# A change to a kernel

A Trainium2 kernel in Tile for eight cores. Each change is traced through the code before it is run; then its result is given, and at the end why.

## The inputs

From the reference program:

~~~python
D_MODEL = 2048
BATCH = 1
SEQ = 1024
DEPTH = 1
CHUNK = 64
Q_BLOCK = 128
GROUP_W = 512
D_MIX = 4 * GROUP_W
EPS = 1e-6
NEG = -1e30
GMLP_BLOCK = 128
A_GROUPS = 4
A_GDIM = GROUP_W // A_GROUPS
B_HEADS = 8
B_HDIM = GROUP_W // B_HEADS
IDX_HEADS = 8
IDX_DIM = 64
TOPK_MAX = 256
T5_BUCKETS = 32
T5_MAX_DIST = 128
C_HEADS = 4
C_NOPE = 128
C_ROPE = 64
C_VDIM = GROUP_W // C_HEADS
C_QK = C_NOPE + C_ROPE
Q_LORA = 384
KV_LORA = 128
ROPE_BASE = 10000.0
D_HEADS = 8
D_HDIM = GROUP_W // D_HEADS
D_LEFT_CHUNKS = 8
D_BAND = (D_LEFT_CHUNKS + 1) * CHUNK
REL_CLIP = 128
IN_SIZES = (
    GROUP_W, GROUP_W, GROUP_W,
    GROUP_W, B_HDIM, B_HDIM, IDX_HEADS * IDX_DIM, IDX_DIM, IDX_HEADS, GROUP_W,
    Q_LORA, KV_LORA, C_ROPE, GROUP_W,
    GROUP_W, GROUP_W, GROUP_W, GROUP_W,
)
IN_COLS = sum(IN_SIZES)
kernel_name = "chunk_causal_hybrid_head_groups"
_first_inputs = setup_float32
_narrow_inputs = setup_float32
~~~

The reference program's inputs, by name, type and shape, before any split over the cores:

~~~text
x: bfloat16 [1, 1024, 2048]
t5_bias: bfloat16 [32, 8]
norm_g: bfloat16 [1, 2048]
w_in: bfloat16 [1, 2048, 6408]
a_v_gain: bfloat16 [1, 512]
a_ws: bfloat16 [1, 4, 128, 128]
a_bs: bfloat16 [1, 4, 128]
b_q_gain: bfloat16 [1, 64]
b_k_gain: bfloat16 [1, 64]
c_qa_gain: bfloat16 [1, 384]
c_kva_gain: bfloat16 [1, 128]
c_w_qb: bfloat16 [1, 384, 768]
c_w_kvb: bfloat16 [1, 128, 1024]
c_q_gain: bfloat16 [1, 192]
c_k_gain: bfloat16 [1, 192]
d_q_gain: bfloat16 [1, 64]
d_k_gain: bfloat16 [1, 64]
d_rel_bias: bfloat16 [1, 257, 8]
w_out: bfloat16 [1, 2048, 2048]
~~~

## The kernel

This version passes the check below.

~~~python
import math
import numpy as np
import ml_dtypes
import concourse.bass as bass
import concourse.tile as tile
from concourse import mybir
from concourse.replica_groups import get_cc_xor_peer_info
BF = mybir.dt.bfloat16
F32 = mybir.dt.float32
HF = mybir.dt.float16
I16 = mybir.dt.int16
ALU = mybir.AluOpType
ACTF = mybir.ActivationFunctionType
AX = mybir.AxisListType
G = [list(range(8))]
NEG = -1e30
EPS = 1e-6
P = 128
S = 1024
NT = 8
KT = 16
def input_shard_spec():
    hd = ("core_a", "core_b")
    al = ("core_a", "core_b", "hbm")
    return {
        "a_v_gain": (None, al),
        "a_ws": (None, hd, None, None),
        "a_bs": (None, hd, None),
        "c_w_qb": (None, None, hd),
        "c_w_kvb": (None, None, hd),
        "d_rel_bias": (None, None, al),
    }
def _bf(a):
    return np.asarray(a, dtype=np.float32).astype(ml_dtypes.bfloat16)
def _t5_bucket(rel):
    nb, max_exact = 16, 8
    ret = np.where(rel > 0, nb, 0)
    n = np.abs(rel)
    nf = np.maximum(n, 1).astype(np.float32)
    large = max_exact + (
        np.log(nf / np.float32(max_exact)) / np.float32(math.log(128 / max_exact)) * np.float32(nb - max_exact)
    ).astype(np.int32)
    large = np.minimum(large, nb - 1)
    return ret + np.where(n < max_exact, n, large)
def _consts():
    c = {}
    c["ident"] = _bf(np.eye(128))
    c["flip"] = _bf(np.eye(128)[::-1])
    m = np.arange(384)
    rel = m - 255
    ob = np.zeros((32, 384))
    ob[_t5_bucket(rel), m] = 1
    c["onehot_t5"] = _bf(ob)
    idx = np.minimum(383 - m, 256)
    od = np.zeros((3, 128, 384))
    od[idx // 128, idx % 128, m] = 1
    c["onehot_rel"] = _bf(od)
    inv = 10000.0 ** (-np.arange(0, 64, 2, dtype=np.float32) / np.float32(64))
    ang = np.arange(S, dtype=np.float32)[:, None] * inv[None, :].astype(np.float32)
    c["cs"] = np.stack([np.cos(ang), np.sin(ang)], axis=1).astype(np.float16)
    adm = np.zeros((8, 8), np.float32)
    for i in range(8):
        for s in range(7):
            adm[i, s] = 0.0 if s >= 7 - i else NEG
    c["adm"] = adm
    dm = np.zeros((128, 128), np.float32)
    dm[:64, 64:] = NEG
    full = np.full((128, 128), NEG, np.float32)
    z = np.zeros((128, 128), np.float32)
    c["cmask"] = _bf(np.stack([np.concatenate([dm, full], 1), np.concatenate([z, dm], 1)]))
    hi = np.zeros((1, 128))
    hi[:, 64:] = 1
    ng = np.full((1, 128), NEG)
    on = np.ones((1, 128))
    c["rows"] = _bf(np.concatenate([hi, ng, on], 1))
    return c
def kernel(tc, ins, outs):
    nc = tc.nc
    x = ins["x"][0]
    w_in = ins["w_in"][0]
    w_out = ins["w_out"][0]
    out = outs[0][0]
    cst = {k: nc.inline_tensor(v, name="k_" + k) for k, v in _consts().items()}
    pid = nc.partition_id()
    par = pid % 2
    from contextlib import ExitStack
    with ExitStack() as es:
        pool = es.enter_context(tc.tile_pool(name="sb", bufs=1))
        work = es.enter_context(tc.tile_pool(name="wk", bufs=2))
        psS = es.enter_context(tc.tile_pool(name="psS", bufs=2, space=bass.MemoryType.PSUM))
        psT = es.enter_context(tc.tile_pool(name="psT", bufs=2, space=bass.MemoryType.PSUM))
        psO = es.enter_context(tc.tile_pool(name="psO", bufs=2, space=bass.MemoryType.PSUM))
        dram = es.enter_context(tc.tile_pool(name="dr", bufs=1, space=bass.MemoryType.DRAM))
        OWNER = {
            "E1ar": ("s13", 3200), "HZr": ("s13", 2048),
            "E1c": ("s14", 1152), "vn": ("s14", 1024),
            "E1cr": ("s0", 9216), "yT": ("s0", 9216),
            "kv2": ("s1", 4096), "dT0": ("s1", 4096),
            "ikw2": ("s2", 2304), "yCr": ("s2", 2304),
            "IQ": ("s3", 2048), "ckT": ("s3", 2048),
            "ikd": ("s4", 2048), "ck1": ("s4", 2048),
            "ikT": ("s5", 2048), "ck0": ("s5", 2048),
            "diag": ("s6", 2048), "kbT": ("s6", 2048),
            "scb": ("s7", 2048), "qbT": ("s7", 2048),
            "iqc": ("s8", 1024), "yD": ("s8", 1024),
            "iqT": ("s9", 1024), "yDr": ("s9", 1024),
            "od": ("s10", 3072), "cko": ("s10", 3072),
            "HZ": ("s11", 4096), "xo2": ("s11", 4096),
            "cqT": ("s12", 3072), "fin": ("s12", 4096),
        }
        SLOT = {}
        for nm_, (sl, by) in OWNER.items():
            SLOT[sl] = max(SLOT.get(sl, 0), by)
        def shaped(v, shape):
            v = v[0:shape[0], 0:int(np.prod(shape[1:]))]
            if len(shape) == 3:
                v = v.rearrange("p (a b) -> p a b", b=shape[2])
            elif len(shape) == 4:
                v = v.rearrange("p (a b c) -> p a b c", b=shape[2], c=shape[3])
            return v
        def T(name, shape, dt=BF):
            if name not in OWNER:
                return pool.tile(shape, dt, name=name)
            sl = OWNER[name][0]
            t_ = pool.tile([P, SLOT[sl] // 2], BF, name=name, tag="slot_" + sl)
            return shaped(t_[:] if dt == BF else t_[:].bitcast(dt), shape)
        def SQ(name, shape, dt=BF):
            t_ = work.tile([P, 2560], BF, name=name, tag="sq", bufs=3)
            return shaped(t_[:] if dt == BF else t_[:].bitcast(dt), shape)
        def sT(name):
            return psS.tile([P, 1024], F32, name=name, tag="s")
        def tT(name, dt=BF):
            t_ = psT.tile([P, 1024], BF, name=name, tag="t")
            return t_[:] if dt == BF else t_[:].bitcast(dt)
        def oT(name):
            return psO.tile([P, 512], F32, name=name, tag="o")
        V, A, GP, PE, SY = nc.vector, nc.scalar, nc.gpsimd, nc.tensor, nc.sync
        def evac(eng, out_, in_):
            if eng is A:
                A.activation(out=out_, in_=in_, func=ACTF.Copy)
            else:
                eng.tensor_copy(out=out_, in_=in_)
        ph1 = tc.tile_pool(name="ph1", bufs=1)
        p1 = ph1.__enter__()
        W1 = p1.tile([P, KT, 225], BF, name="W1")
        W2 = p1.tile([P, KT, 576], BF, name="W2")
        xT = p1.tile([P, KT, S], BF, name="xT")
        def wcols(dst, off, step, n):
            SY.dma_start(out=dst, in_=w_in[:, bass.ds(pid * step + off, n)].rearrange("(k p) c -> p k c", p=P))
        def xload(t):
            SY.dma_start_transpose(out=xT[:, :, t * 256:(t + 1) * 256], in_=x[t * 256:(t + 1) * 256, :])
        def w2load(j):
            wcols(W2[:, :, j * 64:(j + 1) * 64], W2OFF[j], 64, 64)
        W2OFF = [4360, 4872, 5384, 0, 512, 1024, 5896, 2760, 3848]
        ident = T("ident", [P, P])
        SY.dma_start(out=ident[:], in_=cst["ident"][:, :])
        gnr = T("gnr", [KT, P])
        SY.dma_start(out=gnr[:], in_=ins["norm_g"][0].rearrange("(k p) -> k p", p=P))
        wcols(W1[:, :, 0:16], 2048, 16, 16)
        wcols(W1[:, :, 16:25], 2688, 9, 9)
        wcols(W1[:, :, 25:89], 2176, 64, 64)
        wcols(W1[:, :, 89:153], 1536, 64, 64)
        wcols(W1[:, :, 153:225], 3272, 72, 72)
        xload(0)
        xload(1)
        xload(2)
        xload(3)
        for j in range(9):
            w2load(j)
        flip = T("flip", [P, P])
        SY.dma_start(out=flip[:], in_=cst["flip"][:, :])
        ob = T("ob", [32, 384])
        SY.dma_start(out=ob[:], in_=cst["onehot_t5"][:, :])
        od = T("od", [P, 3, 384])
        SY.dma_start(out=od, in_=cst["onehot_rel"][:, :, :].rearrange("a p m -> p a m"))
        t5 = T("t5", [32, 8])
        SY.dma_start(out=t5[:], in_=ins["t5_bias"][:, :])
        farb = T("farb", [P, 8])
        SY.dma_start(out=farb[:], in_=ins["t5_bias"][15:16, :].partition_broadcast(P))
        rb = T("rb", [P, 3])
        SY.dma_start(out=rb[:, 0:2], in_=ins["d_rel_bias"][0, 0:256, :].rearrange("(a p) o -> p (a o)", p=P), allow_slow_non_contiguous=True)
        SY.dma_start(out=rb[0:1, 2:3], in_=ins["d_rel_bias"][0, 256:257, :])
        cmask = T("cmask", [P, 256])
        SY.dma_start(out=cmask[:], in_=cst["cmask"][bass.ds(par, 1), :, :].rearrange("a p m -> p (a m)"))
        rows = T("rows", [1, 384])
        SY.dma_start(out=rows[:], in_=cst["rows"][:, :])
        aws = T("aws", [P, P])
        SY.dma_start(out=aws[:], in_=ins["a_ws"][0, 0])
        abs_ = T("abs", [P, 1])
        SY.dma_start(out=abs_[:], in_=ins["a_bs"][0].rearrange("a p -> p a"), allow_slow_non_contiguous=True)
        admt = T("admt", [P, 8], F32)
        SY.dma_start(out=admt[:], in_=cst["adm"][bass.ds(pid, 1), :].partition_broadcast(P))
        gains = {}
        for nm, n in (("b_q_gain", 64), ("b_k_gain", 64), ("d_q_gain", 64), ("d_k_gain", 64), ("a_v_gain", 64), ("c_q_gain", 192), ("c_k_gain", 192)):
            g = T("g_" + nm, [P, n])
            SY.dma_start(out=g[:], in_=ins[nm][0:1, :].partition_broadcast(P))
            gains[nm] = g
        cs = T("cs", [P, NT, 2, 32], HF)
        SY.dma_start(out=cs[:], in_=cst["cs"][:, :, :].rearrange("(t p) a f -> p t a f", p=P))
        wqb = T("wqb", [P, 3, 192])
        SY.dma_start(out=wqb[:], in_=ins["c_w_qb"][0].rearrange("(k p) c -> p k c", p=P))
        wkvb = T("wkvb", [P, 256])
        SY.dma_start(out=wkvb[:], in_=ins["c_w_kvb"][0])
        qag = T("qag", [P, 3])
        SY.dma_start(out=qag[:], in_=ins["c_qa_gain"][0].rearrange("(k p) -> p k", p=P), allow_slow_non_contiguous=True)
        kvag = T("kvag", [P, 1])
        SY.dma_start(out=kvag[:], in_=ins["c_kva_gain"][0].rearrange("(k p) -> p k", p=P), allow_slow_non_contiguous=True)
        mhalf = T("mhalf", [P, 32], F32)
        GP.memset(mhalf[:], -0.5)
        def rstd_of(name, ss, n, scale, post=None):
            v = T(name + "_v", [P, n], F32)
            V.tensor_scalar(out=v[:], in0=ss, scalar1=scale, scalar2=EPS, op0=ALU.mult, op1=ALU.add)
            r = T(name + "_r", [P, n], F32)
            GP.tensor_tensor(out=r[:], in0=v[:], in1=mhalf[:, 0:n], op=ALU.pow)
            if post is not None:
                V.tensor_scalar(out=r[:], in0=r[:], scalar1=post, scalar2=None, op0=ALU.mult)
            return r
        def exchange(moves):
            with tc.collective(replica_groups=G, shared_outs=[m[0] for m in moves], sems=len(moves)) as cc:
                incs = []
                for i, (dst, src, pat, a2a) in enumerate(moves):
                    kw = {"rearrange": pat} if a2a else {"repeat": pat}
                    incs.append(cc.remote_dma_broadcast_einops(dst, src, remote_sem=cc.sems[i], **kw))
                for i, m in enumerate(moves):
                    cc.wait_inc(cc.sems[i], incs[i], acquire=[m[0]])
        AG = "R p f -> S p R f"
        AA = "R p S f -> S p R f"
        sched = es.enter_context(tc.manual_schedule(engines={mybir.EngineType.PE, mybir.EngineType.DVE, mybir.EngineType.Activation, mybir.EngineType.Pool}))
        gps = tT("gnT")
        PE.transpose(gps[:, 0:KT], gnr[:], ident[0:KT, 0:KT])
        gnf = T("gnf", [P, KT], F32)
        V.tensor_copy(out=gnf[:], in_=gps[:, 0:KT])
        gn64 = T("gn64", [P, KT], F32)
        V.tensor_scalar(out=gn64[:], in0=gnf[:], scalar1=64.0, scalar2=None, op0=ALU.mult)
        ident16 = T("ident16", [P, P], HF)
        V.tensor_copy(out=ident16[:], in_=ident[:])
        W1h = W1[:].bitcast(HF)
        for k in range(KT):
            if k % 3 < 2:
                V.tensor_scalar(out=W1h[:, k, :], in0=W1[:, k, :], scalar1=gn64[:, k:k + 1], scalar2=None, op0=ALU.mult)
            else:
                A.activation(out=W1h[:, k, :], in_=W1[:, k, :], func=ACTF.Copy, scale=gn64[:, k:k + 1])
        def fold2(lo, hi, k, eng):
            if eng is A:
                A.activation(out=W2[:, k, lo:hi], in_=W2[:, k, lo:hi], func=ACTF.Copy, scale=gnf[:, k:k + 1])
            else:
                eng.tensor_scalar(out=W2[:, k, lo:hi], in0=W2[:, k, lo:hi], scalar1=gnf[:, k:k + 1], scalar2=None, op0=ALU.mult)
        E1a = T("E1a", [P, NT, 25], HF)
        E1c = T("E1c", [P, NT, 72], HF)
        IQ = T("IQ", [P, NT, 128], HF)
        ones = T("ones", [P, 1])
        GP.memset(ones[:], 1.0)
        xr = T("xr", [P, 8], F32)
        xr1 = T("xr1", [P, 8], F32)
        xrh = T("xrh", [P, 8], F32)
        xv = T("xv", [P, 8], F32)
        def xsquares(c):
            u = slice(c * 256, (c + 1) * 256)
            sa, sb = SQ("xsa", [P, 6, 256]), SQ("xsb", [P, 10, 256])
            A.activation(out=sa, in_=xT[:, 0:6, u], func=ACTF.Square)
            V.tensor_tensor(out=sb, in0=xT[:, 6:16, u], in1=xT[:, 6:16, u], op=ALU.mult)
            return sa, sb
        def xstats(c, sq_):
            w = slice(2 * c, 2 * c + 2)
            ps_ = tT("xs", F32)
            for t_ in range(2):
                for k_ in range(16):
                    q_ = sq_[0][:, k_] if k_ < 6 else sq_[1][:, k_ - 6]
                    PE.matmul(ps_[:, t_:t_ + 1], lhsT=q_[:, t_ * P:(t_ + 1) * P], rhs=ones[:], start=(k_ == 0), stop=(k_ == 15))
            V.tensor_scalar(out=xv[:, w], in0=ps_[:, 0:2], scalar1=1.0 / 2048, scalar2=EPS, op0=ALU.mult, op1=ALU.add)
            GP.tensor_tensor(out=xr[:, w], in0=xv[:, w], in1=mhalf[:, 0:2], op=ALU.pow)
            V.tensor_scalar(out=xr1[:, w], in0=xr[:, w], scalar1=1.0 / 64, scalar2=None, op0=ALU.mult)
            V.tensor_scalar(out=xrh[:, w], in0=xr[:, w], scalar1=0.5, scalar2=None, op0=ALU.mult)
        def pass1(c, where):
            for i in range(2):
                t = 2 * c + i
                ps = where[i]
                for k in range(KT):
                    PE.matmul(ps[:, 0:225], lhsT=xT[:, k, t * P:(t + 1) * P], rhs=W1h[:, k, :], start=(k == 0), stop=(k == KT - 1))
        def pass1_out(c, where):
            for i in range(2):
                t = 2 * c + i
                ps = where[i]
                for dst, lo, hi in ((IQ[:, t, :], 25, 153), (E1a[:, t, :], 0, 25), (E1c[:, t, :], 153, 225)):
                    if i:
                        A.activation(out=dst, in_=ps[:, lo:hi], func=ACTF.Copy, scale=xr1[:, t:t + 1])
                    else:
                        V.tensor_scalar(out=dst, in0=ps[:, lo:hi], scalar1=xr1[:, t:t + 1], scalar2=None, op0=ALU.mult)
        def banks(c):
            if c == 2:
                return [oT("p1"), oT("p1")]
            ps = sT("p1")
            return [ps[:, 0:512], ps[:, 512:1024]]
        sa = [xsquares(0)]
        w = []
        for c in range(4):
            w.append(banks(c))
            pass1(c, w[c])
            if c < 3:
                sa.append(xsquares(c + 1))
            xstats(c, sa[c])
            pass1_out(c, w[c])
        E1ar = T("E1ar", [P, 8, NT * 25], HF)
        E1cr = T("E1cr", [P, 8, NT * 72], HF)
        IQr = T("IQr", [P, 8, 128], HF)
        exchange([
            (E1ar, E1a[:].rearrange("p t c -> p (t c)"), AG, False),
            (IQr[:], IQ, AA, True),
            (E1cr, E1c.rearrange("p t c -> p (t c)"), AG, False),
        ])
        E1v = E1ar.rearrange("p r (t c) -> p r t c", c=25)
        E1w = E1cr.rearrange("p r (t c) -> p r t c", c=72)
        for k in range(KT):
            fold2(0, 320, k, A if k % 3 == 2 else V)
        gb = dram.tile([8, 384], BF, name="gb")
        gd = dram.tile([1, 384], BF, name="gd")
        gbs = T("gbs", [8, 384])
        gds = T("gds", [1, 384])
        HB = T("HB", [P, 8, 256])
        HD = T("HD", [P, 256])
        farD = T("farD", [1, 384])
        def bias_tables():
            ps = tT("tb", F32)
            PE.matmul(ps[0:8, 0:384], lhsT=t5[:], rhs=ob[:], start=True, stop=True)
            A.activation(out=gbs[:], in_=ps[0:8, 0:384], func=ACTF.Copy)
            SY.dma_start(out=gb[:], in_=gbs[:])
            ps = tT("td", F32)
            for a in range(3):
                n = P if a < 2 else 1
                PE.matmul(ps[0:1, 0:384], lhsT=rb[0:n, a:a + 1], rhs=od[0:n, a, :], start=(a == 0), stop=(a == 2))
            A.activation(out=gds[:], in_=ps[0:1, 0:384], func=ACTF.Copy)
            SY.dma_start(out=gd[:], in_=gds[:])
            gbt = gb[:]
            SY.dma_start(out=HB[:], in_=bass.AP(tensor=gbt.tensor, offset=gbt.offset, ap=[[1, P], [384, 8], [1, 256]]))
            gdt = gd[:]
            SY.dma_start(out=HD[:], in_=bass.AP(tensor=gdt.tensor, offset=gdt.offset, ap=[[1, P], [1, 256]]))
            A.activation(out=farD[:], in_=gds[0:1, 0:1].to_broadcast([1, 384]), func=ACTF.Copy)
        HQ = T("HQ", [P, NT, 192])
        UV = T("UV", [P, NT, 128])
        dsr = T("dsr", [P, NT, 2], F32)
        aj = T("aj", [P, 192])
        def pass2a(t):
            ps = oT("p2")
            for k in range(KT):
                PE.matmul(ps[:, 0:320], lhsT=xT[:, k, t * P:(t + 1) * P], rhs=W2[:, k, 0:320], start=(k == 0), stop=(k == KT - 1))
            A.activation(out=HQ[:, t, :], in_=ps[:, 0:192], func=ACTF.Copy, scale=xr[:, t:t + 1])
            for a in range(2):
                A.activation(out=aj[:, 0:64], in_=ps[:, a * 64:(a + 1) * 64], func=ACTF.Square, scale=xr[:, t:t + 1], accum_out=dsr[:, t, a:a + 1])
            A.activation(out=UV[:, t, :], in_=ps[:, 192:320], func=ACTF.Gelu_apprx_tanh, scale=xr[:, t:t + 1])
        HZ = T("HZ", [P, 2, NT, 128])
        def pass2b(t):
            ps = oT("p3")
            for k in range(KT):
                PE.matmul(ps[:, 0:256], lhsT=xT[:, k, t * P:(t + 1) * P], rhs=W2[:, k, 320:576], start=(k == 0), stop=(k == KT - 1))
            A.activation(out=HZ[:, :, t, :], in_=ps[:, 0:256].rearrange("p (a c) -> p a c", a=2), func=ACTF.Copy, scale=xrh[:, t:t + 1])
        pass2a(0)
        pass2a(1)
        pass2a(2)
        cq = T("cq", [P, 4, 384], HF)
        cqv = E1w.rearrange("p r (j a) c -> p j a r c", a=2)
        GP.tensor_copy(out=cq[:, :, 0:360].rearrange("p j (r c) -> p j r c", c=72), in_=cqv[:, :, bass.ds(par, 1), 0:5, :].rearrange("p j a r c -> p (j a) r c"))
        GP.tensor_copy(out=cq[:, :, 360:384], in_=cqv[:, :, bass.ds(par, 1), 5, 0:24].rearrange("p j a c -> p (j a) c"))
        ckv = T("ckv", [P, NT, 128], HF)
        GP.tensor_copy(out=ckv[:, :, 0:48], in_=E1w[:, 5, :, 24:72])
        GP.tensor_copy(out=ckv[:, :, 48:120], in_=E1w[:, 6, :, :])
        GP.tensor_copy(out=ckv[:, :, 120:128], in_=E1w[:, 7, :, 0:8])
        kr = T("kr", [P, NT, 64], HF)
        GP.tensor_copy(out=kr[:], in_=E1w[:, 7, :, 8:72])
        kv2 = T("kv2", [P, 16, 128], HF)
        src = E1v[:, :, :, 0:16].rearrange("p r t c -> p t r c")
        for d in range(2):
            GP.tensor_copy(out=kv2[:, d * 8:(d + 1) * 8, :].rearrange("p t (r c) -> p t r c", c=16), in_=src)
        kvr = T("kvr", [P, NT, 128], HF)
        GP.tensor_copy(out=kvr[:], in_=kv2[:, bass.ds(pid + 1, 8), :])
        csq = T("csq", [P, 4, 2, 32], HF)
        GP.tensor_copy(out=csq[:], in_=cs[:].rearrange("p (j a) b f -> p j a b f", a=2)[:, :, bass.ds(par, 1), :, :].rearrange("p j a b f -> p (j a) b f"))
        def sumsq(name, src_, n, d):
            sq = SQ(name + "_sq", [P, n, d])
            V.tensor_tensor(out=sq, in0=src_, in1=src_, op=ALU.mult)
            ss = T(name + "_ss", [P, n], F32)
            V.tensor_reduce(out=ss[:], in_=sq, axis=AX.X, op=ALU.add)
            return ss
        def rope(dst, src_, n, cos, sin, name):
            t1 = work.tile([P, NT, 2, 32], HF, name=name + "_t1", tag="rp")[:, 0:n]
            t2 = work.tile([P, NT, 2, 32], HF, name=name + "_t2", tag="rp")[:, 0:n]
            s4 = src_.rearrange("p n (a f) -> p n a f", a=2)
            d4 = dst.rearrange("p n (a f) -> p n a f", a=2)
            GP.tensor_tensor(out=t1, in0=s4, in1=cos.unsqueeze(2).to_broadcast([P, n, 2, 32]), op=ALU.mult)
            GP.tensor_tensor(out=t2, in0=s4, in1=sin.unsqueeze(2).to_broadcast([P, n, 2, 32]), op=ALU.mult)
            GP.tensor_tensor(out=d4[:, :, 0, :], in0=t1[:, :, 0, :], in1=t2[:, :, 1, :], op=ALU.subtract)
            GP.tensor_tensor(out=d4[:, :, 1, :], in0=t2[:, :, 0, :], in1=t1[:, :, 1, :], op=ALU.add)
        ikw2 = T("ikw2", [P, 16, 72], HF)
        src = E1v[:, :, :, 16:25].rearrange("p r t c -> p t r c")
        for d in range(2):
            V.tensor_copy(out=ikw2[:, d * 8:(d + 1) * 8, :].rearrange("p t (r c) -> p t r c", c=9), in_=src)
        ikd = T("ikd", [P, NT, 2, 64], HF)
        for d in range(2):
            V.tensor_copy(out=ikd[:, :, d, :], in_=ikw2[:, bass.ds(pid + 1, 8), 0:64])
        iw = T("iw", [P, 8], F32)
        V.tensor_scalar(out=iw[:], in0=ikw2[:, bass.ds(pid, 1), 64:72].rearrange("p a c -> p (a c)"), scalar1=(8 ** -0.5) * 0.125, scalar2=None, op0=ALU.mult)
        cqs = sumsq("cq", cq[:], 4, 384)
        cqr = rstd_of("cqr", cqs[:], 4, 1.0 / 384)
        cks = sumsq("ck", ckv[:], NT, 128)
        ckr = rstd_of("ckr", cks[:], 8, 1.0 / 128)
        iqc = T("iqc", [P, 8, 64], HF)
        A.activation(out=iqc, in_=IQr[:, :, 0:64], func=ACTF.Copy)
        ps = tT("ikTp", HF)
        for s in range(8):
            PE.transpose(ps[:, s * P:(s + 1) * P], ikd[:, s].rearrange("p a c -> p (a c)"), ident16[:])
        ikT = T("ikT", [P, S], HF)
        V.tensor_copy(out=ikT, in_=ps)
        ps = tT("iqTp", HF)
        for h in range(4):
            PE.transpose(ps[:, h * P:(h + 1) * P], iqc[:, 2 * h:2 * h + 2].rearrange("p a c -> p (a c)"), ident16[:])
        iqT = T("iqT", [P, 4, P], HF)
        V.tensor_copy(out=iqT.rearrange("p a c -> p (a c)"), in_=ps[:, 0:512])
        krs_ = sumsq("kr", kr[:], NT, 64)
        kss = sumsq("bk", kvr[:, :, 0:64], NT, 64)
        kbr = rstd_of("kbr", kss[:], 8, 1.0 / 64)
        qss = sumsq("bq", IQr[:, :, 64:128], NT, 64)
        qbr = rstd_of("qbr", qss[:], 8, 1.0 / 64)
        krg = T("krg", [P, NT, 64], HF)
        krr = kr[:]
        for k in range(3, KT, 4):
            fold2(320, 576, k, GP)
        GP.tensor_tensor(out=krg[:], in0=kr[:], in1=gains["c_k_gain"][:, 128:192].unsqueeze(1).to_broadcast([P, NT, 64]), op=ALU.mult)
        rope(krr, krg[:], NT, cs[:, :, 0, :], cs[:, :, 1, :], "kr")
        gqb = T("gqb", [P, 64], F32)
        V.scalar_tensor_tensor(out=gqb[:], in0=gains["b_q_gain"][:], scalar=0.125, in1=gains["b_k_gain"][:], op0=ALU.mult, op1=ALU.mult)
        kb = T("kb", [P, NT, 65])
        qb = T("qb", [P, NT, 65])
        GP.tensor_tensor(out=kb[:, :, 0:64], in0=kvr[:, :, 0:64], in1=kbr[:].unsqueeze(2).to_broadcast([P, NT, 64]), op=ALU.mult)
        GP.memset(kb[:, 0:6, 64:65], 1.0)
        GP.memset(kb[:, 6:8, 64:65], 0.0)
        GP.tensor_tensor(out=qb[:, :, 0:64], in0=IQr[:, :, 64:128], in1=qbr[:].unsqueeze(2).to_broadcast([P, NT, 64]), op=ALU.mult)
        GP.tensor_tensor(out=qb[:, :, 0:64], in0=qb[:, :, 0:64], in1=gqb[:].unsqueeze(1).to_broadcast([P, NT, 64]), op=ALU.mult)
        GP.tensor_copy(out=qb[:, :, 64], in_=farb[:])
        gqk = T("gqk", [P, 192], F32)
        GP.tensor_tensor(out=gqk[:, 0:128], in0=gains["c_q_gain"][:, 0:128], in1=gains["c_k_gain"][:, 0:128], op=ALU.mult)
        GP.tensor_copy(out=gqk[:, 128:192], in_=gains["c_q_gain"][:, 128:192])
        diag = T("diag", [P, 8, P])
        for h in range(8):
            V.tensor_scalar(out=diag[:, h, :], in0=ident[:], scalar1=iw[:, h:h + 1], scalar2=None, op0=ALU.mult)
        pass2a(3)
        bias_tables()
        relu = []
        for h in range(8):
            o = (h % 2) * 64
            lg = sT("lg")
            for c in range(2):
                PE.matmul(lg[:, c * 512:(c + 1) * 512], lhsT=iqT[o:o + 64, h // 2, :], rhs=ikT[o:o + 64, c * 512:(c + 1) * 512], start=True, stop=True)
            r = work.tile([P, S], BF, name="relu", tag=("p" if h % 2 else "pt"), bufs=4)
            if h % 2 == 0:
                A.activation(out=r[:], in_=lg[:], func=ACTF.Relu)
            else:
                V.tensor_scalar(out=r[:], in0=lg[:], scalar1=0.0, scalar2=None, op0=ALU.max)
            relu.append(r)
            if h % 2:
                pass2a(4 + h // 2)
            if h == 5:
                for j in range(4):
                    V.tensor_scalar(out=cq[:, j, :], in0=cq[:, j, :], scalar1=cqr[:, j:j + 1], scalar2=None, op0=ALU.mult)
                wqbh, wkvbh = wqb[:].bitcast(HF), wkvb[:].bitcast(HF)
                qagf = T("qagf", [P, 4], F32)
                V.tensor_copy(out=qagf[:, 0:3], in_=qag[:])
                V.tensor_copy(out=qagf[:, 3:4], in_=kvag[:])
                for a in range(3):
                    V.tensor_scalar(out=wqbh[:, a, :], in0=wqb[:, a, :], scalar1=qagf[:, a:a + 1], scalar2=None, op0=ALU.mult)
                V.tensor_scalar(out=wkvbh, in0=wkvb[:], scalar1=qagf[:, 3:4], scalar2=None, op0=ALU.mult)
            if h % 2:
                for k in range(h // 2, KT, 4):
                    if k % 4 != 3:
                        fold2(320, 576, k, A if k % 4 == 1 else V)
            if h == 7:
                for t in range(NT):
                    V.tensor_scalar(out=ckv[:, t, :], in0=ckv[:, t, :], scalar1=ckr[:, t:t + 1], scalar2=None, op0=ALU.mult)
        cqT = T("cqT", [P, 4, 3, P], HF)
        ckT = T("ckT", [P, NT, P], HF)
        for u in range(2):
            ps = tT("cqTp", HF)
            for j in range(2):
                for a in range(3):
                    PE.transpose(ps[:, (j * 3 + a) * P:(j * 3 + a + 1) * P], cq[:, u * 2 + j, a * P:(a + 1) * P], ident16[:])
            evac(A, cqT[:, u * 2:u * 2 + 2].rearrange("p j a c -> p (j a c)"), ps[:, 0:768])
        ps = tT("ckTp", HF)
        for t in range(NT):
            PE.transpose(ps[:, t * P:(t + 1) * P], ckv[:, t, :], ident16[:])
        evac(A, ckT.rearrange("p a c -> p (a c)"), ps)
        dTs = T("dT0", [64, 2, S])
        vss = sumsq("v", UV[:, :, 64:128], NT, 64)
        vssa = T("vssa", [P, 8, NT], F32)
        exchange([(vssa[:], vss[:], AG, False)])
        dr = rstd_of("dr", dsr[:].rearrange("p t a -> p (t a)"), 16, 1.0 / 64)
        gqd = T("gqd", [P, 64], F32)
        V.scalar_tensor_tensor(out=gqd[:], in0=gains["d_q_gain"][:], scalar=0.125, in1=gains["d_k_gain"][:], op0=ALU.mult, op1=ALU.mult)
        dqk = T("dqk", [P, NT, 2, 64])
        V.tensor_tensor(out=dqk[:], in0=HQ[:, :, 0:128].rearrange("p t (a c) -> p t a c", a=2), in1=dr[:].rearrange("p (t a) -> p t a", a=2).unsqueeze(3).to_broadcast([P, NT, 2, 64]), op=ALU.mult)
        V.tensor_tensor(out=dqk[:, :, 0, :], in0=dqk[:, :, 0, :], in1=gqd[:].unsqueeze(1).to_broadcast([P, NT, 64]), op=ALU.mult)
        sc = sT("sc")
        for c in range(2):
            for h in range(8):
                PE.matmul(sc[:, c * 512:(c + 1) * 512], lhsT=diag[:, h, :], rhs=relu[h][:, c * 512:(c + 1) * 512], start=(h == 0), stop=(h == 7))
        scb = T("scb", [P, S])
        V.tensor_tensor(out=scb.rearrange("p (s j) -> p s j", j=P), in0=sc[:].rearrange("p (s j) -> p s j", j=P), in1=admt[:].unsqueeze(2).to_broadcast([P, 8, P]), op=ALU.add)
        V.memset(scb[0:64, 960:1024], NEG)
        gt = T("gt", [P, S])
        key = T("key", [P, S], I16)
        eqm = T("eqm", [P, S])
        Mk = T("Mk", [P, S])
        tr = T("tr", [P, 1], F32)
        cnt = T("cnt", [P, 1], F32)
        gq = T("gq", [P, 1], F32)
        need = T("need", [P, 1], F32)
        zer = T("zer", [P, 1])
        GP.memset(zer[:], 0.0)
        def topk_steps():
            bits = scb.bitcast(I16)
            sgn = gt[:].bitcast(I16)
            V.tensor_scalar(out=sgn, in0=bits, scalar1=0.0, scalar2=32767.0, op0=ALU.is_lt, op1=ALU.mult)
            yield
            V.tensor_tensor(out=key[:], in0=bits, in1=sgn, op=ALU.bitwise_xor)
            yield
            fill_bits = int(np.asarray(NEG, np.float32).astype(ml_dtypes.bfloat16).view(np.int16))
            fill_key = float(-1 - (fill_bits + 32768))
            V.memset(tr[:], 0.0)
            for b in range(16):
                step = float(2 ** (15 - b))
                V.tensor_scalar(out=eqm[:], in0=key[:], scalar1=tr[:], scalar2=None, op0=ALU.is_ge, op1=ALU.add, accum_out=cnt[:])
                V.tensor_scalar(out=gq[:], in0=cnt[:], scalar1=255.5, scalar2=step, op0=ALU.is_ge, op1=ALU.mult)
                V.scalar_tensor_tensor(out=tr[:], in0=tr[:], scalar=(-step / 2 if b < 15 else -1.0), in1=gq[:], op0=ALU.add, op1=ALU.add)
                yield
            V.tensor_scalar(out=tr[:], in0=tr[:], scalar1=fill_key + 1.0, scalar2=None, op0=ALU.max)
            V.tensor_scalar(out=gt[:], in0=key[:], scalar1=tr[:], scalar2=None, op0=ALU.is_gt, op1=ALU.add, accum_out=cnt[:])
            yield
            V.tensor_scalar(out=need[:], in0=cnt[:], scalar1=-1.0, scalar2=256.0, op0=ALU.mult, op1=ALU.add)
            yield
            V.tensor_scalar(out=eqm[:], in0=key[:], scalar1=tr[:], scalar2=None, op0=ALU.is_equal)
            yield
            cum = SQ("cum", [P, S], F32)
            V.tensor_tensor_scan(out=cum, data0=eqm[:], data1=zer[:].to_broadcast([P, S]), initial=0.0, op0=ALU.add, op1=ALU.add)
            yield
            V.scalar_tensor_tensor(out=eqm[:], in0=cum, scalar=need[:], in1=eqm[:], op0=ALU.is_le, op1=ALU.mult)
            V.tensor_tensor(out=gt[:], in0=gt[:], in1=eqm[:], op=ALU.add)
            yield
            V.tensor_scalar(out=Mk[:], in0=gt[:], scalar1=1.0, scalar2=-NEG, op0=ALU.subtract, op1=ALU.mult)
            yield
        tk = topk_steps()
        def fill(n):
            for _ in range(n):
                next(tk, None)
        krs = T("krs", [P, NT], F32)
        qs_ = T("qs_", [P, 4], F32)
        ks_ = T("ks_", [P, NT], F32)
        cqh = T("cqh", [P, 4, 192], HF)
        ckh = T("ckh", [P, NT, 128], HF)
        cvh = T("cvh", [P, NT, 128])
        cqo = T("cqo", [P, 4, 192], HF)
        cko = T("cko", [P, NT, 192], HF)
        ps = tT("wTp")
        PE.transpose(ps[:, 0:P], aws[:], ident[:])
        wT = T("wT", [P, P])
        A.activation(out=wT[:], in_=ps[:, 0:P], func=ACTF.Copy)
        V.memset(wT[64:128, 0:64], 0.0)
        absf = T("absf", [P, 1], F32)
        V.tensor_copy(out=absf[:], in_=abs_[:])
        ua = T("ua", [P, NT, 64])
        def gate(name, z, shape):
            th = SQ(name + "_t", [P] + shape)
            A.activation(out=th, in_=z, func=ACTF.Tanh)
            g = T(name + "_g", [P] + shape)
            V.scalar_tensor_tensor(out=g[:], in0=th, scalar=1.0, in1=z, op0=ALU.add, op1=ALU.mult)
            return g
        def transposed(na, nb, src_, n):
            a_ = T(na, [P, n * P], HF)
            b_ = T(nb, [64, n * P], HF)
            ps = tT(na, HF)
            for t in range(n):
                PE.transpose(ps[:, t * P:(t + 1) * P], src_[:, t, 0:128], ident16[:])
            evac(V, a_[:], ps[:, 0:n * P])
            ps = tT(nb, HF)
            for t in range(n):
                PE.transpose(ps[0:64, t * P:(t + 1) * P], src_[:, t, 128:192], ident16[:])
            evac(A, b_[:], ps[0:64, 0:n * P])
            return a_, b_
        V.memset(HD[64:128, 192:256], NEG)
        dT = []
        for a in range(2):
            ps = tT("dTp")
            for t in range(NT):
                PE.transpose(ps[0:64, t * P:(t + 1) * P], dqk[:, t, a, :], ident[:])
            evac(A if a else V, dTs[:, a, :], ps[0:64, :])
            dT.append(dTs[:, a, :])
        pass2b(0)
        yD = T("yD", [P, NT, 64])
        yC = T("yC", [P, 4, 2, P])
        yB = T("yB", [P, 8, 64])
        gBCb = []
        bT = []
        def scores_d(b):
            k0 = max(0, b - 4)
            n = b - k0 + 1
            s_ps = sT("ds")
            nfar = max(0, n - 2)
            N = n * P
            parts = []
            for a in range(0, N, 512):
                e = min(a + 512, N)
                parts.append((a, e, dT[0][:, b * P:(b + 1) * P], dT[1][:, k0 * P + a:k0 * P + e]))
            if nfar:
                parts.append((0, nfar * P, rows[0:1, 256:384], farD[0:1, 0:nfar * P]))
            if b >= 4:
                parts.append((0, 64, rows[0:1, 0:128], rows[0:1, 128:192]))
            a = N - min(n, 2) * P
            while a < N:
                e = min(N, (a // 512 + 1) * 512)
                parts.append((a, e, flip[:], HD[:, 256 - N + a:256 - N + e]))
                a = e
            for i, (a, e, l, r) in enumerate(parts):
                first = all(not (pa // 512 == a // 512) for pa, pe, _, _ in parts[:i])
                last = all(not (pa // 512 == a // 512) for pa, pe, _, _ in parts[i + 1:])
                PE.matmul(s_ps[:, a:e], lhsT=l, rhs=r, start=first, stop=last)
            return s_ps, n
        def scores_c(j):
            n = 2 * j + 2
            N = n * P
            s_ps = sT("cs")
            for a in range(0, N, 512):
                e = min(N, a + 512)
                PE.matmul(s_ps[:, a:e], lhsT=cq0[:, j * P:(j + 1) * P], rhs=ck0[:, a:e], start=True, stop=False)
                PE.matmul(s_ps[:, a:e], lhsT=cq1[:, j * P:(j + 1) * P], rhs=ck1[:, a:e], start=False, stop=(e < N))
            PE.matmul(s_ps[:, N - 256:N], lhsT=ident[:], rhs=cmask[:], start=False, stop=True)
            return s_ps, n
        def scores_b(h):
            kbT, qbT = bT
            s_ps = sT("bs")
            for c in range(2):
                PE.matmul(s_ps[:, c * 512:(c + 1) * 512], lhsT=qbT[:, h * P:(h + 1) * P], rhs=kbT[:, c * 512:(c + 1) * 512], start=True, stop=False)
            PE.matmul(s_ps[:, 768:1024], lhsT=flip[:], rhs=HB[:, h, :], start=False, stop=False)
            for c in range(2):
                PE.matmul(s_ps[:, c * 512:(c + 1) * 512], lhsT=ident[:], rhs=Mk[:, c * 512:(c + 1) * 512], start=False, stop=True)
            return s_ps, 8
        def done_d(b, o, rs):
            V.tensor_scalar(out=yD[:, b, :], in0=o[:, 0:64], scalar1=rs[:], scalar2=None, op0=ALU.mult)
        def done_c(j, o, rs):
            V.tensor_scalar(out=yC[:, j, :, :], in0=o[:, 0:128].unsqueeze(1).to_broadcast([P, 2, P]), scalar1=rs[:], scalar2=None, op0=ALU.mult)
        def done_b(h, o, rs):
            V.scalar_tensor_tensor(out=yB[:, h, :], in0=o[:, 0:64], scalar=rs[:], in1=gBCb[0][:, h, 0:64], op0=ALU.mult, op1=ALU.mult)
        units = []
        for b in range(NT):
            units.append((scores_d, b, (lambda j, k0=max(0, b - 4): HQ[:, k0 + j, 128:192]), 64, done_d, A))
        for j in range(4):
            units.append((scores_c, j, (lambda j_: cvh[:, j_, :]), 128, done_c, A))
        for h in range(8):
            units.append((scores_b, h, (lambda j: kvr[:, j, 64:128]), 64, done_b, V if h % 2 else A))
        live = {}
        def stage_s(u):
            fn, arg = units[u][0], units[u][1]
            s_ps, n = fn(arg)
            N = n * P
            nm = work.tile([P, 1], F32, name="nm", tag="nm", bufs=4)
            V.tensor_reduce(out=nm[:], in_=s_ps[:, 0:N], axis=AX.X, op=ALU.max, negate=True)
            p = work.tile([P, S], BF, name="p", tag="p", bufs=4)
            sm = work.tile([P, 1], F32, name="sm", tag="sm", bufs=4)
            live[u] = (p, sm, n, nm, s_ps)
        def stage_e(u):
            p, sm, n, nm, s_ps = live[u]
            A.activation(out=p[:, 0:n * P], in_=s_ps[:, 0:n * P], func=ACTF.Exp, bias=nm[:], accum_out=sm[:])
            live[u] = (p, sm, n)
        def stage_t(u):
            p, sm, n = live[u]
            pt_ps = tT("pT")
            for j in range(n):
                PE.transpose(pt_ps[:, j * P:(j + 1) * P], p[:, j * P:(j + 1) * P], ident[:])
            pt = work.tile([P, S], BF, name="pt", tag="pt", bufs=4)
            evac(units[u][5], pt[:, 0:n * P], pt_ps[:, 0:n * P])
            rs = work.tile([P, 1], F32, name="rs", tag="rs", bufs=4)
            V.reciprocal(out=rs[:], in_=sm[:])
            live[u] = (pt, rs, n)
        def stage_o(u):
            pt, rs, n = live.pop(u)
            _, arg, vget, dv, done, _ = units[u]
            o = oT("pv")
            for j in range(n):
                PE.matmul(o[:, 0:dv], lhsT=pt[:, j * P:(j + 1) * P], rhs=vget(j), start=(j == 0), stop=(j == n - 1))
            done(arg, o, rs)
        yT = T("yT", [P, KT, P])
        def y_transposed(kb_, f):
            ps = tT("yTp")
            for a in range(4):
                PE.transpose(ps[:, a * P:(a + 1) * P], f[:, a * P:(a + 1) * P], ident[:])
            evac(A, yT[:, kb_:kb_ + 4, :].rearrange("p a c -> p (a c)"), ps[:, 0:512])
        order = [0, 1, 2, 3, 12, 13, 14, 15, 8, 9, 10, 11, 4, 5, 6, 7]
        ops = []
        def op_part(c, lo, hi):
            if lo == 0 and c % 2 == 0:
                ops.append(sT("op"))
            ps = ops[c // 2][:, (c % 2) * 512:(c % 2 + 1) * 512]
            for i in range(lo, hi):
                k = order[i]
                PE.matmul(ps, lhsT=yT[:, k, :], rhs=wo[:, k, c * 512:(c + 1) * 512], start=(i == 0), stop=(i == 15))
            return ps
        WOJ = [0, 1, 6, 7, 4, 5, 2, 3]
        HZr = T("HZr", [P, 8, 128])
        def c_queries():
            cqp = sT("cqp")
            for j in range(4):
                for a in range(3):
                    PE.matmul(cqp[:, j * 256:j * 256 + 192], lhsT=cqT[:, j, a, :], rhs=wqbh[:, a, :], start=(a == 0), stop=(a == 2))
            for j in range(4):
                A.activation(out=aj[:], in_=cqp[:, j * 256:j * 256 + 192], func=ACTF.Square, accum_out=qs_[:, j:j + 1])
            V.tensor_tensor(out=cqh[:], in0=cqp[:].rearrange("p (j c) -> p j c", c=256)[:, :, 0:192], in1=gqk[:].unsqueeze(1).to_broadcast([P, 4, 192]), op=ALU.mult)
        def c_keys(u):
            ckp = sT("ckp")
            for t in range(4):
                PE.matmul(ckp[:, t * 256:(t + 1) * 256], lhsT=ckT[:, u * 4 + t, :], rhs=wkvbh, start=True, stop=True)
            for t in range(4):
                A.activation(out=aj[:, 0:128], in_=ckp[:, t * 256:t * 256 + 128], func=ACTF.Square, accum_out=ks_[:, u * 4 + t:u * 4 + t + 1])
            ck4 = ckp[:].rearrange("p (t c) -> p t c", c=256)
            A.activation(out=ckh[:, u * 4:u * 4 + 4, :], in_=ck4[:, :, 0:128], func=ACTF.Copy)
            V.tensor_copy(out=cvh[:, u * 4:u * 4 + 4, :], in_=ck4[:, :, 128:256])
        wo = None
        def woload(j):
            A.dma_start(out=wo[:, j * 2:(j + 1) * 2, :], in_=w_out[j * 256:(j + 1) * 256, :].rearrange("(k p) c -> p k c", p=P))
        for u in range(len(units) + 3):
            if u == 8:
                ck0, ck1 = transposed("ck0", "ck1", cko, NT)
            if u == 9:
                for i, (nm, s_) in enumerate((("kbT", kb), ("qbT", qb))):
                    ps = tT(nm)
                    for t in range(NT):
                        PE.transpose(ps[0:65, t * P:(t + 1) * P], s_[:, t, :], ident[:])
                    d = T(nm, [65, S])
                    evac(A, d, ps[0:65, :])
                    bT.append(d)
            if u == 12:
                fill(100)
            if u < len(units):
                stage_s(u)
            if 0 <= u - 2 < len(units):
                stage_t(u - 2)
            if u < len(units):
                stage_e(u)
            if u == 0:
                c_queries()
                qr_ = rstd_of("cqhr", qs_[:], 4, 1.0 / 192, 192 ** -0.5)
            if u in (1, 2):
                c_keys(u - 1)
            if u == 2:
                rope(cqo[:, :, 128:192], cqh[:, :, 128:192], 4, csq[:, :, 0, :], csq[:, :, 1, :], "q")
                V.tensor_tensor(out=ks_[:], in0=ks_[:], in1=krs_[:], op=ALU.add)
                kr_ = rstd_of("ckhr", ks_[:], 8, 1.0 / 192)
            if u < 7:
                pass2b(u + 1)
            fill(2)
            if u == 4:
                for j in range(4):
                    V.tensor_scalar(out=cqo[:, j, 0:128], in0=cqh[:, j, 0:128], scalar1=qr_[:, j:j + 1], scalar2=None, op0=ALU.mult)
                for j in range(4):
                    V.tensor_scalar(out=cqo[:, j, 128:192], in0=cqo[:, j, 128:192], scalar1=qr_[:, j:j + 1], scalar2=None, op0=ALU.mult)
            if u in (4, 5):
                for t in range((u - 4) * 4, (u - 3) * 4):
                    V.tensor_scalar(out=cko[:, t, 0:128], in0=ckh[:, t, :], scalar1=kr_[:, t:t + 1], scalar2=None, op0=ALU.mult)
                    V.tensor_scalar(out=cko[:, t, 128:192], in0=krr[:, t, :], scalar1=kr_[:, t:t + 1], scalar2=None, op0=ALU.mult)
            if u == 5:
                vsst = T("vsst", [P, NT], F32)
                V.tensor_reduce(out=vsst[:], in_=vssa[:].rearrange("p r t -> p t r"), axis=AX.X, op=ALU.add)
                vr = rstd_of("vr", vsst[:], 8, 1.0 / 512)
                vn = T("vn", [P, NT, 64])
                GP.tensor_tensor(out=vn, in0=UV[:, :, 64:128], in1=vr[:].unsqueeze(2).to_broadcast([P, NT, 64]), op=ALU.mult)
                GP.tensor_tensor(out=vn, in0=vn, in1=gains["a_v_gain"][:].unsqueeze(1).to_broadcast([P, NT, 64]), op=ALU.mult)
            if u == 6:
                cq0, cq1 = transposed("cq0", "cq1", cqo, 4)
                ph1.__exit__(None, None, None)
                ph2 = es.enter_context(tc.tile_pool(name="ph2", bufs=1))
                wo = ph2.tile([P, KT, 2048], BF, name="wo")
                exchange([(HZr, HZ[:, 1], AA, True)])
            if u >= 3:
                stage_o(u - 3)
            if u == 7:
                gAD = gate("gAD", HZ[:, 0], [NT, 128])
                gA, gD = gAD[:, :, 0:64], gAD[:, :, 64:128]
                GP.tensor_tensor(out=ua[:], in0=UV[:, :, 0:64], in1=gA, op=ALU.mult)
            if u == 8:
                sg = oT("sg")
                PE.matmul(sg[:, 0:512], lhsT=wT[:], rhs=vn.rearrange("p t c -> p (t c)"), start=True, stop=True)
                yA = T("yA", [P, NT, 64])
                V.scalar_tensor_tensor(out=yA[:].rearrange("p t c -> p (t c)"), in0=sg[:, 0:512], scalar=absf[:], in1=ua[:].rearrange("p t c -> p (t c)"), op0=ALU.add, op1=ALU.mult)
            if 7 <= u < 15:
                woload(WOJ[u - 7])
            if u == 10:
                GP.tensor_tensor(out=yD, in0=yD, in1=gD, op=ALU.mult)
                yAr = T("yAr", [P, 8, 64])
                yDr = T("yDr", [P, 8, 64])
                exchange([(yAr[:], yA[:], AA, True), (yDr, yD, AA, True)])
            if u == 11:
                gBCb.append(gate("gBC", HZr, [8, 128]))
                xo2 = T("xo2", [P, 2048])
                SY.dma_start(out=xo2, in_=x[bass.ds(pid * P, P), :])
            if u == 14:
                yCr = T("yCr", [P, 8, P])
                exchange([(yCr, yC[:].rearrange("p j a c -> p (j a) c"), AA, True)])
            if u == 16:
                y_transposed(0, yAr[:].rearrange("p r c -> p (r c)"))
                y_transposed(12, yDr.rearrange("p r c -> p (r c)"))
            if u == 18:
                yCg = T("yCg", [P, 4, 2, 64])
                V.tensor_tensor(
                    out=yCg[:],
                    in0=yCr.rearrange("p (h a) (d c) -> p h a d c", a=2, d=2)[:, :, bass.ds(par, 1), :, :].rearrange("p h a d c -> p (h a) d c"),
                    in1=gBCb[0][:].rearrange("p (h d) c -> p h d c", d=2)[:, :, :, 64:128],
                    op=ALU.mult,
                )
                y_transposed(8, yCg[:].rearrange("p h d c -> p (h d c)"))
            if u == 20:
                for c in range(4):
                    op_part(c, 0, 3)
            if u == 21:
                for c in range(4):
                    op_part(c, 3, 7)
            if u == 22:
                for c in range(4):
                    op_part(c, 7, 12)
        fin = T("fin", [P, 4, 512])
        y_transposed(4, yB[:].rearrange("p h c -> p (h c)"))
        for c in range(4):
            ps = op_part(c, 12, 16)
            V.tensor_tensor(out=fin[:, c, :], in0=ps, in1=xo2[:, c * 512:(c + 1) * 512], op=ALU.add)
            SY.dma_start(out=out[0:P, c * 512:(c + 1) * 512], in_=fin[:, c, :])
        bigt = dram.tile([4, 8, P, 512], BF, name="big")
        big = bigt[:].rearrange("c r p f -> p c r f")
        with tc.collective(replica_groups=G, shared_outs=[bigt[:]], sems=4) as cc:
            for arm in tc.SwitchCoreId([mybir.EngineType.Pool, mybir.EngineType.SP], n=128):
                r = arm.logical % 8
                if r == 0:
                    cc.wait_entry_barrier(synchronizes=[bigt[:]])
                    tot = sum(bin(get_cc_xor_peer_info(arm.logical + k, k).peer_dma_mask).count("1") for k in range(1, 8))
                    for c in range(4):
                        cc.wait_inc(cc.sems[c], tot, acquire=[big[:, c, 1:8, :]])
                        SY.dma_start(out=out[P:S, c * 512:(c + 1) * 512], in_=bigt[:][c, 1:8].rearrange("r p f -> (r p) f"))
                else:
                    info = get_cc_xor_peer_info(arm.logical, r)
                    for c in range(4):
                        cc.remote_dma(big[:, c, r, :], fin[:, c, :], remote_sem=cc.sems[c], pid=info.peer_pid, routing_id=info.peer_routing_id, dma_engine_mask=info.peer_dma_mask)
~~~

## The check

Each version is built for the chip and then run in the instruction-level simulator with its race detector on. The run must end, and the outputs must be finite and agree with the reference within bounds. A version can fail by a data race, a semaphore race, a deadlock, NaN or inf, wrong values, a read of memory that it has not written, or a refusal by the build. The simulator fills memory that was never written with NaN and refuses most reads of bytes that still belong to an earlier tile. Tile gives a tile its slot at its first write; tiles of one tag take their slots in the order in which the code first writes them, while other ready work may be reordered; a deadlock over slots is found when the kernel is built.

## Change 1, to the kernel above

~~~diff
--- before.py
+++ after.py
@@ -398,10 +398,6 @@
             V.tensor_copy(out=ikd[:, :, d, :], in_=ikw2[:, bass.ds(pid + 1, 8), 0:64])
         iw = T("iw", [P, 8], F32)
         V.tensor_scalar(out=iw[:], in0=ikw2[:, bass.ds(pid, 1), 64:72].rearrange("p a c -> p (a c)"), scalar1=(8 ** -0.5) * 0.125, scalar2=None, op0=ALU.mult)
-        cqs = sumsq("cq", cq[:], 4, 384)
-        cqr = rstd_of("cqr", cqs[:], 4, 1.0 / 384)
-        cks = sumsq("ck", ckv[:], NT, 128)
-        ckr = rstd_of("ckr", cks[:], 8, 1.0 / 128)
         iqc = T("iqc", [P, 8, 64], HF)
         A.activation(out=iqc, in_=IQr[:, :, 0:64], func=ACTF.Copy)
         ps = tT("ikTp", HF)
@@ -414,6 +410,10 @@
             PE.transpose(ps[:, h * P:(h + 1) * P], iqc[:, 2 * h:2 * h + 2].rearrange("p a c -> p (a c)"), ident16[:])
         iqT = T("iqT", [P, 4, P], HF)
         V.tensor_copy(out=iqT.rearrange("p a c -> p (a c)"), in_=ps[:, 0:512])
+        cqs = sumsq("cq", cq[:], 4, 384)
+        cqr = rstd_of("cqr", cqs[:], 4, 1.0 / 384)
+        cks = sumsq("ck", ckv[:], NT, 128)
+        ckr = rstd_of("ckr", cks[:], 8, 1.0 / 128)
         krs_ = sumsq("kr", kr[:], NT, 64)
         kss = sumsq("bk", kvr[:, :, 0:64], NT, 64)
         kbr = rstd_of("kbr", kss[:], 8, 1.0 / 64)
@@ -568,7 +568,8 @@
             th = SQ(name + "_t", [P] + shape)
             A.activation(out=th, in_=z, func=ACTF.Tanh)
             g = T(name + "_g", [P] + shape)
-            V.scalar_tensor_tensor(out=g[:], in0=th, scalar=1.0, in1=z, op0=ALU.add, op1=ALU.mult)
+            V.tensor_scalar(out=th, in0=th, scalar1=1.0, scalar2=None, op0=ALU.add)
+            GP.tensor_tensor(out=g[:], in0=th, in1=z, op=ALU.mult)
             return g
         def transposed(na, nb, src_, n):
             a_ = T(na, [P, n * P], HF)
@@ -583,6 +584,7 @@
             evac(A, b_[:], ps[0:64, 0:n * P])
             return a_, b_
         V.memset(HD[64:128, 192:256], NEG)
+        fill(2)
         dT = []
         for a in range(2):
             ps = tT("dTp")
@@ -590,6 +592,7 @@
                 PE.transpose(ps[0:64, t * P:(t + 1) * P], dqk[:, t, a, :], ident[:])
             evac(A if a else V, dTs[:, a, :], ps[0:64, :])
             dT.append(dTs[:, a, :])
+        fill(3)
         pass2b(0)
         yD = T("yD", [P, NT, 64])
         yC = T("yC", [P, 4, 2, P])
@@ -717,7 +720,7 @@
                 A.activation(out=aj[:, 0:128], in_=ckp[:, t * 256:t * 256 + 128], func=ACTF.Square, accum_out=ks_[:, u * 4 + t:u * 4 + t + 1])
             ck4 = ckp[:].rearrange("p (t c) -> p t c", c=256)
             A.activation(out=ckh[:, u * 4:u * 4 + 4, :], in_=ck4[:, :, 0:128], func=ACTF.Copy)
-            V.tensor_copy(out=cvh[:, u * 4:u * 4 + 4, :], in_=ck4[:, :, 128:256])
+            A.activation(out=cvh[:, u * 4:u * 4 + 4, :], in_=ck4[:, :, 128:256], func=ACTF.Copy)
         wo = None
         def woload(j):
             A.dma_start(out=wo[:, j * 2:(j + 1) * 2, :], in_=w_out[j * 256:(j + 1) * 256, :].rearrange("(k p) c -> p k c", p=P))
@@ -741,6 +744,7 @@
             if u < len(units):
                 stage_e(u)
             if u == 0:
+                fill(2)
                 c_queries()
                 qr_ = rstd_of("cqhr", qs_[:], 4, 1.0 / 192, 192 ** -0.5)
             if u in (1, 2):
@@ -749,18 +753,13 @@
                 rope(cqo[:, :, 128:192], cqh[:, :, 128:192], 4, csq[:, :, 0, :], csq[:, :, 1, :], "q")
                 V.tensor_tensor(out=ks_[:], in0=ks_[:], in1=krs_[:], op=ALU.add)
                 kr_ = rstd_of("ckhr", ks_[:], 8, 1.0 / 192)
+                GP.tensor_tensor(out=cqo[:, :, 0:128], in0=cqh[:, :, 0:128], in1=qr_[:].unsqueeze(2).to_broadcast([P, 4, 128]), op=ALU.mult)
+                GP.tensor_tensor(out=cqo[:, :, 128:192], in0=cqo[:, :, 128:192], in1=qr_[:].unsqueeze(2).to_broadcast([P, 4, 64]), op=ALU.mult)
+                GP.tensor_tensor(out=cko[:, :, 0:128], in0=ckh[:], in1=kr_[:].unsqueeze(2).to_broadcast([P, NT, 128]), op=ALU.mult)
+                GP.tensor_tensor(out=cko[:, :, 128:192], in0=krr, in1=kr_[:].unsqueeze(2).to_broadcast([P, NT, 64]), op=ALU.mult)
             if u < 7:
                 pass2b(u + 1)
             fill(2)
-            if u == 4:
-                for j in range(4):
-                    V.tensor_scalar(out=cqo[:, j, 0:128], in0=cqh[:, j, 0:128], scalar1=qr_[:, j:j + 1], scalar2=None, op0=ALU.mult)
-                for j in range(4):
-                    V.tensor_scalar(out=cqo[:, j, 128:192], in0=cqo[:, j, 128:192], scalar1=qr_[:, j:j + 1], scalar2=None, op0=ALU.mult)
-            if u in (4, 5):
-                for t in range((u - 4) * 4, (u - 3) * 4):
-                    V.tensor_scalar(out=cko[:, t, 0:128], in0=ckh[:, t, :], scalar1=kr_[:, t:t + 1], scalar2=None, op0=ALU.mult)
-                    V.tensor_scalar(out=cko[:, t, 128:192], in0=krr[:, t, :], scalar1=kr_[:, t:t + 1], scalar2=None, op0=ALU.mult)
             if u == 5:
                 vsst = T("vsst", [P, NT], F32)
                 V.tensor_reduce(out=vsst[:], in_=vssa[:].rearrange("p r t -> p t r"), axis=AX.X, op=ALU.add)
@@ -825,7 +824,6 @@
         for c in range(4):
             ps = op_part(c, 12, 16)
             V.tensor_tensor(out=fin[:, c, :], in0=ps, in1=xo2[:, c * 512:(c + 1) * 512], op=ALU.add)
-            SY.dma_start(out=out[0:P, c * 512:(c + 1) * 512], in_=fin[:, c, :])
         bigt = dram.tile([4, 8, P, 512], BF, name="big")
         big = bigt[:].rearrange("c r p f -> p c r f")
         with tc.collective(replica_groups=G, shared_outs=[bigt[:]], sems=4) as cc:
@@ -835,6 +833,7 @@
                     cc.wait_entry_barrier(synchronizes=[bigt[:]])
                     tot = sum(bin(get_cc_xor_peer_info(arm.logical + k, k).peer_dma_mask).count("1") for k in range(1, 8))
                     for c in range(4):
+                        SY.dma_start(out=out[0:P, c * 512:(c + 1) * 512], in_=fin[:, c, :])
                         cc.wait_inc(cc.sems[c], tot, acquire=[big[:, c, 1:8, :]])
                         SY.dma_start(out=out[P:S, c * 512:(c + 1) * 512], in_=bigt[:][c, 1:8].rearrange("r p f -> (r p) f"))
                 else:
~~~

### Trace

1. The diff, hunk by hunk.
- `cqs/cqr/cks/ckr` move below the `ikT`/`iqT` block (tag `sq`, tiles `cq_sq`, `ck_sq`).
- `gate`: one V instruction becomes V `th + 1` in place and a Pool multiply into `g`.
- `fill(2)` after the HD memset, `fill(3)` after the dT loop, `fill(2)` at u == 0.
- `c_keys`: the `cvh` evacuation moves from V to A.
- `cqo`/`cko` scaling moves from V at u == 4, 5 to four Pool instructions at u == 2.
- The `out[0:P]` DMA leaves the c loop and enters the `r == 0` arm.

2. Moved statistics. Does anything read `cqr` or `ckr` in the gap? The crossed block touches `iqc`, `ikd`, `ikT`, `iqT` and two `tT` tiles only. First readers are `if h == 5` (`cqr`) and `if h == 7` (`ckr`), both later. The inputs `cq` and `ckv` are overwritten only at those same places. The `sq` sequence remains `cq, ck, kr, bk, bq, v`, since no other SQ tile lies in the crossed block. On V, `ikT` and `iqT` evacuations now precede the sums and depend on PE and A work that needs none of the sums. No cycle arises.

3. `gate` operands. Pool may not touch PSUM. `th` is an SQ tile in SBUF; `z` is `HZ[:, 0]` or `HZr`, both SBUF; `g` is SBUF. Shapes are [128, 8, 128] throughout. The in-place V write has the same start and step as its read, so no partial overlap occurs. Precision: `th` is already bf16, and `1 + th` is rounded to bf16 once more, a relative error near 2^-9, on an operand of a bf16 product. That does not reach the size of a wrong value.

4. `gate` on an in-order Pool queue: can the new wait close a loop? At u == 7 Pool waits for V's add, which waits for A's Tanh on `HZ`; `ua` follows on Pool and needed `gA` anyway. At u == 11 Pool waits for V, for A's Tanh, for `HZr`, which the exchange at u == 6 delivers. Ahead of it in program order is the exchange of `yAr`/`yDr` at u == 10; its sources come from V and Pool work of u <= 10. Behind it is the u == 14 exchange of `yC`, produced by `done_c`, which does not read `gBC`. The first V reader of `gBC` is `done_b(0)` at u == 15. No core must pass its `gBC` before another can send at u == 6 or 10. The chain is acyclic across cores too.

5. Count the top-k steps. Yields: sign 1, key 2, bisection 3 to 18, `gt` 19, `need` 20, equal 21, `cum` 22, merge 23, `Mk` 24. New fills: 2, then 5 before `pass2b(0)`; u == 0 adds 4, giving 9; u = 1 gives 11; u = 4 gives 17; u = 7 gives 23; u = 8 finishes 24. `fill(100)` at u == 12 finds nothing left, and `next(tk, None)` accepts that. `Mk` is read first by `scores_b(0)` at u == 12, after step 24.

6. Are the earlier reads initialised? Steps 1 and 2 read `scb`, written by the add and the memset before `topk_steps` is defined; `fill` and `tk` precede `gate` in the text. `zer` was set by Pool earlier. Step 1's `gt` is its own tile. `scb` shares s7 with `qbT`, whose first write is at u == 9; the last `scb` read is step 2, now even earlier.

7. The `cum` tile now precedes `gAD_t` by being written at u == 7's `fill(2)`, where the gate stands later in that iteration. Sequence: `v, cum, gAD_t, gBC_t` over three slots. `cum` gets a slot freed by `bk_sq`; `gBC_t` needs the slot of `v_sq`, long dead. Slot bytes: `cum` 4096 against 5120. All added fill work is on V and waits on nothing but V and Pool's `zer`, so PE and A are only delayed.

8. `cvh` on A. `ck4[:, :, 128:256]` is [128, 4, 128] fp32 PSUM, the output bf16 SBUF; legal for ScalarE. The `ckp` tile now has all readers on A, and PE's next use of that slot waits for them. A's work here needs only the ckp matmuls, already issued on PE before. First `cvh` reader is `stage_o(8)` at u == 11.

9. `cqo`/`cko` on Pool at u == 2. Who writes the inputs? `cqh` and `qs_` come at u == 0, `qr_` also; `ckh` rows 0:4 at u == 1 and rows 4:8 by `c_keys(1)`, which stands above `if u == 2`. `kr_` is made just before the four lines. `krr` was rotated long before. The rope writes `cqo[:, :, 128:192]` before its in-place scaling. Both have the same partitions, hence the same Q7 core share; the dependency is tracked besides.

10. Shapes: `qr_` [128, 4] broadcasts to 128 and 64 columns, `kr_` [128, 8] likewise. fp16 by fp32 mixing on Pool is handled per element in fp32, as the Trainium skill states for the ordinary elementwise path. All operands are SBUF.

11. Does `cko` arrive too early over `od`? Both are in s10. `od` is last read by `bias_tables`, before the relu loop; `cko` is first written at u == 2. The slot holds 3072 bytes and `cko` needs 8·192·2 = 3072. Readers: `cqo` at u == 6, `cko` at u == 8, both afterwards. Pool's `vn` at u == 5 is merely queued behind.

12. The output. Do cores r != 0 now lack something required? They never wrote `out[P:S]`, and what they wrote to `out[0:P]` was block `pid`, not block 0. Only core 0 holds a full result: `out[0:P]` from its `fin`, `out[P:S]` from `big` 1 to 7. Core 0 still writes all four column ranges.

13. In the arm, SP is one of the two named engines. Trips c = 0, 1, 2 and 3: DMA `fin[:, c]`, wait `cc.sems[c]` for `tot`, DMA `big[c]`. `fin` has V writers before the switch, and the other arm reads `fin` by `remote_dma` the same way, so the dependency crosses the switch through the tile. The new DMA adds nothing to `cc.sems`. Destinations are disjoint rows. Senders need no data from core 0, so its extra DMAs only delay it. How the builder counts DMA completions in one arm is unseen; the arm already holds SP DMAs.

14. Weighing. No step found a fault. The riskiest new access is the `fin` read inside the switch arm; its ordering rests on the tracked write `V.tensor_tensor(out=fin[:, c, :], ...)`. Next is the early `cko` write, closed by `c_keys(u - 1)` standing before `if u == 2`. The forecast is a pass.

Verdict before the run: it passes the check (chance of passing: 87 in 100).

### Result

The version passed the check.

## Why change 1 passed

A near version was refused by the build:

~~~text
ValueError: I-1531: Engine Pool is invalid for TensorScalarPtr instruction. Must be DVE. A scalar_tensor_tensor runs only on the Vector engine (DVE), and the compiler refuses the program. Use nc.vector.scalar_tensor_tensor
~~~

From that version to this one:

~~~diff
--- before.py
+++ after.py
@@ -569,5 +569,6 @@
             A.activation(out=th, in_=z, func=ACTF.Tanh)
             g = T(name + "_g", [P] + shape)
-            GP.scalar_tensor_tensor(out=g[:], in0=th, scalar=1.0, in1=z, op0=ALU.add, op1=ALU.mult)
+            V.tensor_scalar(out=th, in0=th, scalar1=1.0, scalar2=None, op0=ALU.add)
+            GP.tensor_tensor(out=g[:], in0=th, in1=z, op=ALU.mult)
             return g
         def transposed(na, nb, src_, n):
~~~

The change moves the last multiply of `gate` from Vector to Pool. One way to break it was to move the fused instruction unchanged.

The near version did that with `GP.scalar_tensor_tensor(out=g[:], in0=th, scalar=1.0, in1=z, ...)`. The build stopped with "Engine Pool is invalid for TensorScalarPtr instruction. Must be DVE". That one line, against two in this version, is all that differs.

This version splits the work. `V.tensor_scalar(out=th, in0=th, scalar1=1.0, ...)` keeps the add on Vector, and `GP.tensor_tensor(out=g[:], in0=th, in1=z, op=ALU.mult)` gives Pool a plain two-input multiply. The same form already runs on Pool in `rope`. Its operands `th`, `HZ[:, 0]` or `HZr`, and `g` all lie in SBUF, which Pool requires, since the Trainium skill's PSUM page bars it from PSUM. The kernel before the change had the fused form of `gate` on `V`, the one engine that accepts it.

The deciding rule, that `scalar_tensor_tensor` runs only on the Vector engine, comes from the message. The split computes the same product, with one extra bf16 rounding of `1 + th`. The near version yields no program, so none of it reaches a chip; this version on a chip is not run.

The trace in hindsight. The forecast was right, but step 3 closed legality too narrowly: it tested "Pool may not touch PSUM" and operand shapes, not whether Pool accepts the instruction form, which is what the near version failed on.

Step 13's "wait `cc.sems[c]` for `tot`" is false as an executed step: `cc.wait_inc` only declares the count, and the later DMA that reads the `acquire` buffer waits. The `fin` DMA therefore needs no count itself, though on SP it may queue behind the `big` DMA of an earlier trip, which does. Two smaller slips: step 2's "only" leaves out the reads of `IQr` and `ident16`, which the moved lines do not write, and step 3's "near 2^-9" understates the bound of a bf16 rounding, which is 2^-8; neither alters the forecast.

Recounted and right: 24 top-k steps, 23 reached at u == 7, `cum` at step 22, 3072 bytes for `cko`, first `gBC` reader at u == 15. Step 13 left the builder's DMA counting in the arm unseen; the pass settles that doubt for the check only.

To carry over. When an elementwise instruction moves from Vector to Pool, check that Pool accepts that instruction form as well as that every operand is in SBUF. A fused `scalar_tensor_tensor` is refused there, while a plain `tensor_tensor` multiply is accepted.
